# A change to a kernel

A Trainium2 kernel in Tile. Each change is traced through the code before it is run; then its result is given, and at the end why.

## The inputs

From the reference program:

~~~python
D_MODEL = 1024
BATCH = 1
SEQ = 512
DEPTH = 2
HEAD_DIM = 64
A_HEADS = 4
B_HEADS = 6
C_Q_HEADS = 6
C_KV_HEADS = 2
C_GROUP = C_Q_HEADS // C_KV_HEADS
A_W = A_HEADS * HEAD_DIM
B_W = B_HEADS * HEAD_DIM
C_W = C_Q_HEADS * HEAD_DIM
C_KV_W = C_KV_HEADS * HEAD_DIM
Q_BLOCK = 128
BAND_BLOCK = 128
SWA_WINDOW = 128
DILATED_PATTERNS = ((128, 1), (512, 4), (2048, 16))
ROPE_THETA = 10000.0
RMS_EPS = 1e-6
SPLIT_SIZES = (A_W, A_W, A_W, A_HEADS, A_W,
               B_W, B_W, B_W, B_W,
               C_W, C_KV_W, C_KV_W, C_W,
               D_MODEL, D_MODEL, D_MODEL)
IN_COLS = sum(SPLIT_SIZES)
kernel_name = "hybrid_fox_dilated_swa_gated_block"
_drawn_inputs = setup_inputs
def setup_inputs(seed: int = 0) -> dict:
    key = jax.random.key(seed)
    ks = jax.random.split(key, 10)
    f32 = jnp.float32
    x = jax.random.normal(ks[0], (BATCH, SEQ, D_MODEL), f32)
    norm_g = 1.0 + 0.05 * jax.random.normal(ks[1], (DEPTH, D_MODEL), f32)
    w_in = jax.random.normal(ks[2], (DEPTH, D_MODEL, IN_COLS), f32) * D_MODEL ** -0.5
    b_forget = 2.5 + 0.5 * jax.random.normal(ks[3], (DEPTH, A_HEADS), f32)
    sinks = 0.5 * jax.random.normal(ks[4], (DEPTH, C_Q_HEADS), f32)
    w_br_a = jax.random.normal(ks[5], (DEPTH, A_W, D_MODEL), f32) * A_W ** -0.5
    w_br_b = jax.random.normal(ks[6], (DEPTH, B_W, D_MODEL), f32) * B_W ** -0.5
    w_br_c = jax.random.normal(ks[7], (DEPTH, C_W, D_MODEL), f32) * C_W ** -0.5
    w_out = jax.random.normal(ks[8], (DEPTH, D_MODEL, D_MODEL), f32) * D_MODEL ** -0.5
    final_norm_g = 1.0 + 0.05 * jax.random.normal(ks[9], (D_MODEL,), f32)
    return {"x": x, "norm_g": norm_g, "w_in": w_in, "b_forget": b_forget, "sinks": sinks,
            "w_br_a": w_br_a, "w_br_b": w_br_b, "w_br_c": w_br_c, "w_out": w_out,
            "final_norm_g": final_norm_g}
def setup_inputs(seed=0):
    import zlib
    import numpy as np
    out = dict(_drawn_inputs(seed))
    spreads = {}
    factors = {'norm_g': 2.834, 'sinks': 8.0}
    for name, (base, spread) in spreads.items():
        noise = np.random.default_rng([zlib.crc32(name.encode()), seed]).standard_normal(out[name].shape)
        drawn = base * np.exp(spread * noise) if base else spread * noise
        out[name] = __import__('jax').numpy.asarray(drawn.astype(out[name].dtype))
    for name, factor in factors.items():
        out[name] = (out[name] * factor).astype(out[name].dtype)
    return out
~~~

## The kernel

This version passes the check below. Parts that the changes do not touch are left out, as marked.

~~~python
from contextlib import ExitStack
import concourse.bass as bass
import concourse.tile as tile
from concourse import mybir
from concourse._compat import with_exitstack
F32 = mybir.dt.float32
F32R = mybir.dt.float32r
I32 = mybir.dt.int32
AF = mybir.ActivationFunctionType
ALU = mybir.AluOpType
P = 128
S = 512
D = 1024
L = 2
KT = 8
HD = 64
EPS = 1e-6
BIG = 1e30
COL = dict(qa=0, ka=256, va=512, fa=768, za=772, qb=1028, kb=1412, vb=1796, zb=2180,
           qc=2564, kc=2948, vc=3076, zc=3204, ga=3588, gb=4612, gc=5636)
NBR = (2, 3, 3)
CH = 520
URG = 200
LATE = (0, 1, 2, 3, 4, 5, 7, 6)
RING = 7
RINGH = 10
def _chunks():
    out = []
    for l in range(L):
        for k in range(KT):
            out.append((("v", l, k), 512))
        for j in range(4):
            out.append((("f", l, j), 520))
        cols = []
        for n, w in (("qa", 2), ("ka", 2), ("za", 2), ("qb", 3), ("kb", 3), ("zb", 3),
                     ("qc", 3), ("kc", 1), ("zc", 3), ("ga", 8), ("gb", 8), ("gc", 8)):
            cols += [COL[n] + P * i for i in range(w)]
        for c in cols:
            for h in range(2):
                out.append((("u", l, c, h), 512))
        for br in range(3):
            for i in range(8):
                out.append((("p", l, br, i), P * NBR[br]))
        for e in range(8):
            for h in range(2):
                out.append((("o", l, e, h), 512))
    return out
def _offsets():
    off, at = {}, 0
    for key, n in _chunks():
        off[key] = (at, n)
        at += P * n
    return off, at
@with_exitstack
def tile_trunk(ctx: ExitStack, tc: tile.TileContext, xT, wpk, gT, gfT, bfg, snk,
               mask_a, mask_b, mask_c, ident_d, upper_d, cos_d, sin_d, out):
    nc = tc.nc
    off, _ = _offsets()
    sb = ctx.enter_context(tc.tile_pool(name="sb", bufs=1))
    pp = ctx.enter_context(tc.tile_pool(name="pp", bufs=1, space=bass.MemoryType.PSUM))
    uid = [0]
    def T(shape, dt, tag, bufs=1):
        uid[0] += 1
        return sb.tile(shape, dt, tag=tag, name=f"{tag}_{uid[0]}", bufs=bufs)
    def PS(tag, bufs):
        uid[0] += 1
        return pp.tile([P, S], F32, tag=tag, name=f"{tag}_{uid[0]}", bufs=bufs)
    def mm_bank():
        return PS("mm", 3)
    def att_bank():
        return PS("att", 4)
    def pv_bank():
        return PS("pv", 1)
    def tmp():
        return T([P, S], F32, "tmp", 7)
    def y_slot(n, dt=F32R):
        return T([P, CH], dt, f"y{n}")[:, :S]
    def rd(ap):
        return ap.bitcast(F32)
    def const(src, shape, tag):
        t = T(shape, F32, tag)
        nc.sync.dma_start(t, src)
        return t
    g_sb = T([P, L, KT], F32, "g")
    nc.scalar.dma_start(g_sb, gT)
    x1d = tc.dram_tile([P, KT, S], F32, name="x1d")
    ones = T([P, 1], F32, "ones")
    nc.vector.memset(ones, 1.0)
    items = []
    def urgent(fn):
        def run():
            with tc.high_priority(URG):
                fn()
        return run
    def step(pe, chunks=()):
        items.append((list(chunks), pe))
    def do(*fns):
        for fn in fns:
            if fn is not None:
                items.append((None, fn))
    def mm3(ps, wh, wl, xh, xl, first, last, part=False):
        nc.tensor.matmul(ps, wh, xh, start=first, stop=False, skip_group_check=part)
        nc.tensor.matmul(ps, wh, xl, start=False, stop=False, skip_group_check=part)
        nc.tensor.matmul(ps, wl, xh, start=False, stop=last, skip_group_check=part)
    def unit(l, col):
        return [("u", l, col, h) for h in range(2)]
    def run_unit(HL, xh, xl, order=tuple(range(KT))):
        ps = mm_bank()
        for k in order:
            wh, wl = HL[k // 4]
            c = (k % 4) * P
            mm3(ps, wh[:, c:c + P], wl[:, c:c + P], xh[k], xl[k], k == order[0], k == order[-1])
        return ps
    XH, XL = [None] * KT, [None] * KT
    st = {}
    def split_x(x, l, k, parts=1):
        XH[k] = T([P, S], F32R, f"xh{k}")
        XL[k] = T([P, S], F32R, f"xl{k}")
        g = g_sb[:, l, k:k + 1]
        w = S // parts
        for c in range(0, S, w):
            c = slice(c, c + w)
            nc.scalar.activation(XH[k][:, c], x[:, c], AF.Copy, scale=g)
        for c in range(0, S, w):
            c = slice(c, c + w)
            nc.vector.scalar_tensor_tensor(XL[k][:, c], x[:, c], g, rd(XH[k][:, c]),
                                           op0=ALU.mult, op1=ALU.subtract)
    def square_sum(x, k):
        if k == 0:
            st["acc"] = T([P, S], F32, "ys", 2)
            nc.scalar.activation(st["acc"], x, AF.Square)
        else:
            sq = tmp()
            nc.scalar.activation(sq, x, AF.Square)
            eng = nc.vector if k == KT - 1 else nc.gpsimd
            eng.tensor_tensor(st["acc"], st["acc"], sq, op=ALU.add)
    def rms_pe(_, tbs=range(4), accs=("acc",)):
        ps = st["ss"] = pv_bank()
        for n, tb in enumerate(tbs):
            for j, a in enumerate(accs):
                nc.tensor.matmul(ps[:, tb:tb + 1], st[a][:, n * P:(n + 1) * P], ones,
                                 start=j == 0, stop=j == len(accs) - 1)
    def rms_post(tbs=range(4)):
        c = slice(tbs[0], tbs[-1] + 1)
        v, t, vh = (T([P, 4], F32, n)[:, c] for n in ("rv", "rt", "rh"))
        seed = T([P, 4], I32, "r0")[:, c]
# ... lines 147 to 157 left out
    def rms_root(tbs):
        c = slice(tbs[0], tbs[-1] + 1)
        v, t, y = (T([P, 4], F32, n)[:, c] for n in ("rv", "rt", "rh"))
        st["r"] = T([P, 4], F32, "r")
        ss = st["ss"][:, c]
        nc.scalar.activation(y, ss, AF.Sqrt, scale=1.0 / D, bias=st["eps"])
        nc.vector.tensor_scalar(v, ss, -0.5 / D, -0.5 * EPS, op0=ALU.mult, op1=ALU.add)
        nc.vector.reciprocal(y, y)
        nc.vector.tensor_tensor(t, y, y, op=ALU.mult)
        nc.vector.tensor_tensor(t, t, v, op=ALU.mult)
        nc.vector.scalar_tensor_tensor(st["r"][:, c], t, 1.5, y, op0=ALU.add, op1=ALU.mult)
    def root_warm():
        st["eps"] = T([P, 1], F32, "eps")
        nc.vector.memset(st["eps"], EPS)
        nc.scalar.activation(T([P, 1], F32, "warm"), ones, AF.Sqrt)
    def rbc_pe(_, tbs=range(4)):
        ps = st["rb"] = pv_bank()
        for n, tb in enumerate(tbs):
            nc.tensor.transpose(ps[:, n * P:(n + 1) * P],
                                st["r"][:, tb:tb + 1].to_broadcast([P, P]), st["ident"])
    def rbc_post():
        rbc = st["rbc"] = T([P, S], F32, "rbc")
        nc.scalar.copy(rbc, st["rb"])
    def v_item(l, k):
        def pe(HL):
            if k == 0:
                st["vb"] = [att_bank() for _ in range(4)]
            wh, wl = HL[0]
            for tb in range(4):
                xh, xl = XH[k][:, tb * P:(tb + 1) * P], XL[k][:, tb * P:(tb + 1) * P]
                ps = st["vb"][tb]
                nc.tensor.matmul(ps, xh, wh[:, :S], start=k == 0, stop=False)
                nc.tensor.matmul(ps, xh, wl[:, :S], start=False, stop=False)
                nc.tensor.matmul(ps, xl, wh[:, :S], start=False, stop=k == KT - 1)
        step(pe, [("v", l, k)])
    def vbc_evac():
        st["VB"] = []
        for tb in range(4):
            t = T([P, 8, P], F32R, f"vb{tb}")
            ps = st["vb"][tb].rearrange("p (h d) -> p h d", h=8)
            r = st["r"][:, tb:tb + 1]
            nc.scalar.activation(t[:, :, :HD], ps, AF.Copy, scale=r)
            nc.vector.scalar_tensor_tensor(t[:, :, HD:], ps, r, rd(t[:, :, :HD]),
                                           op0=ALU.mult, op1=ALU.subtract)
            st["VB"].append(t)
    def va_item(l):
        W = 260
        def one(HL, tb, ps):
            n = 0
            for j in range(4):
                wh, wl = HL[j]
                for kk in range(2):
                    k = 2 * j + kk
                    xh, xl = XH[k][:, tb * P:(tb + 1) * P], XL[k][:, tb * P:(tb + 1) * P]
                    w = slice(kk * W, (kk + 1) * W)
                    nc.tensor.matmul(ps[:, :W], xh, wh[:, w], start=k == 0, stop=False)
                    nc.tensor.matmul(ps[:, :W], xh, wl[:, w], start=False, stop=False)
                    nc.tensor.matmul(ps[:, :W], xl, wh[:, w], start=False, stop=k == KT - 1)
        def pe(HL):
            st["va"] = []
            for tb in range(4):
                ps = att_bank() if tb == 3 else mm_bank()
                one(HL, tb, ps)
                st["va"].append(ps)
        def post():
            st["VA"] = []
            f = st["f"] = T([P, 4, 4], F32, "f")
            for tb in range(4):
                t = T([P, 4, P], F32R, f"va{tb}")
                ps = st["va"][tb]
                p3 = ps[:, :256].rearrange("p (h d) -> p h d", h=4)
                r = st["r"][:, tb:tb + 1]
                nc.vector.scalar_tensor_tensor(f[:, tb, :], ps[:, 256:260], r,
                                               st["bf"][:, 4 * l:4 * l + 4],
                                               op0=ALU.mult, op1=ALU.add)
                nc.scalar.activation(t[:, :, :HD], p3, AF.Copy, scale=r)
                nc.vector.scalar_tensor_tensor(t[:, :, HD:], p3, r, rd(t[:, :, :HD]),
                                               op0=ALU.mult, op1=ALU.subtract)
                st["VA"].append(t)
            e = T([P, 4, 4], F32, "fe")
            nc.scalar.activation(e, f, AF.Abs)
            nc.scalar.activation(e, e, AF.Exp, scale=-1.0)
            nc.scalar.activation(e, e, AF.Ln, bias=1.0)
            lf = st["lf"] = T([P, 4, 4], F32, "lf")
            nc.vector.scalar_tensor_tensor(lf, f, 0.0, e, op0=ALU.min, op1=ALU.subtract)
        return pe, post, [("f", l, j) for j in range(4)]
    def cum_pe(_):
        ps = st["cu"] = pv_bank()
        lf = st["lf"]
        o3 = ps[:, 0:16].rearrange("p (b h) -> p b h", b=4)
        nc.tensor.matmul(ps[:, 0:16], st["upper"], lf.rearrange("p b h -> p (b h)"),
                         start=True, stop=False)
        ob = ones.to_broadcast([P, P])
        for b in range(3):
            n = 3 - b
            nc.tensor.matmul(o3[:, b + 1:4, :], ob, lf[:, b:b + 1, :].to_broadcast([P, n, 4]),
                             start=False, stop=b == 2)
    def cum_post():
        c8 = T([P, 16], F32, "c8")
        ch = T([P, 16], F32R, "ch")
        cc = st["cc"] = T([P, 16, 2], F32, "cc")
        nc.vector.tensor_scalar(c8, st["cu"][:, 0:16], -8.0, None, op0=ALU.mult)
        nc.vector.tensor_copy(ch, c8)
        nc.vector.tensor_copy(cc[:, :, 0], rd(ch))
        nc.vector.tensor_tensor(cc[:, :, 1], c8, rd(ch), op=ALU.subtract)
    def crow_prep(p):
        cb = st["cb"] = T([P, 4, P], F32, "tmp", 7)
        cc = st["cc"].rearrange("p (b h) t -> p b h t", b=4)
        c4 = cb.rearrange("p b (w r) -> p b w r", w=4)
        for n, h in ((0, 2 * p + 1), (2, 2 * p)):
            nc.vector.tensor_copy(c4[:, :, n:n + 2, :],
                                  cc[:, :, h, :].unsqueeze(3).to_broadcast([P, 4, 2, 32]))
    def crow_item(p):
        def pe(_):
            ps = st["cr"] = mm_bank()
            for tb in range(4):
                nc.tensor.transpose(ps[:, tb * P:(tb + 1) * P], st["cb"][:, tb, :], st["ident"])
        def post():
            ps = st["cr"]
            nc.scalar.copy(st["K2", 2 * p][HD:, :], ps[HD:, :])
            nc.scalar.copy(st["K2", 2 * p + 1][:HD, :], ps[:HD, :])
        return pe, post
    def qk_tile():
        return T([P, S], F32R, "qk", 12)
    def plain(ps):
        t = tmp()
        nc.vector.tensor_tensor(t, ps, st["rbc"], op=ALU.mult)
        return t
    def rope_1(ps):
        x, sw, t = plain(ps), tmp(), tmp()
        for a, b in ((0, 32), (32, 0), (64, 96), (96, 64)):
            nc.sync.dma_start(sw[a:a + 32, :], x[b:b + 32, :])
        nc.gpsimd.tensor_tensor(t, x, st["cos"], op=ALU.mult)
        return t, sw
    def rope_2(t, sw):
        nc.vector.tensor_tensor(sw, sw, st["sin"], op=ALU.mult)
        nc.vector.tensor_tensor(t, t, sw, op=ALU.add)
    def q_fill(t, h, aug):
        for o in range(2):
            a, b = slice(HD * o, HD * o + HD), slice(HD - HD * o, 2 * HD - HD * o)
            q = st["QS", h + o] = qk_tile()
            if aug:
                q2 = st["Q2", h + o] = qk_tile()
                nc.gpsimd.memset(rd(q2[b, :]), 1.0 / 32)
            nc.scalar.copy(q[a, :], t[a, :])
            nc.vector.tensor_tensor(q[b, :], t[a, :], rd(q[a, :]), op=ALU.subtract)
            if aug:
                nc.scalar.copy(q2[a, :], t[a, :])
    def k_fill(t, h, aug):
        for o in range(2):
            a, b = slice(HD * o, HD * o + HD), slice(HD - HD * o, 2 * HD - HD * o)
            kh = st["KH", h + o] = qk_tile()
            k2 = st["K2", h + o] = qk_tile()
            nc.scalar.copy(kh[a, :], t[a, :])
            nc.vector.tensor_tensor(k2[a, :], t[a, :], rd(kh[a, :]), op=ALU.subtract)
            nc.scalar.copy(kh[b, :], t[a, :])
            if not aug:
                nc.gpsimd.tensor_tensor(k2[b, :], t[a, :], rd(kh[a, :]), op=ALU.subtract)
    def qk_item(l, kind, n, h):
# ... lines 317 to 319 left out
        def pe(HL):
            d["ps"] = run_unit(HL, XH, XL)
        def p1():
            if rope:
                d["t"], d["sw"] = rope_1(d["ps"])
            else:
                d["t"] = plain(d["ps"])
        def p2():
            fill(d["t"], h, True)
        def p3():
            rope_2(d["t"], d["sw"])
            fill(d["t"], h, False)
        return unit(l, COL[kind] + P * n), pe, p1, None if rope else p2, p3 if rope else None
    def z_item(l, kind, n, pair):
        d = {}
        def pe(HL):
            d["ps"] = run_unit(HL, XH, XL)
        def p1():
            zr = d["zr"] = tmp()
            nc.vector.scalar_tensor_tensor(zr, d["ps"], 0.25, st["rbc"], op0=ALU.mult, op1=ALU.mult)
            sz = st["sz", pair] = T([P, S], F32, "sz", 2)
            nc.scalar.activation(sz, zr, AF.Tanh, scale=2.0)
        def p2():
            sz = st["sz", pair]
            nc.vector.scalar_tensor_tensor(sz, sz, 1.0, d["zr"], op0=ALU.add, op1=ALU.mult)
        return unit(l, COL[kind] + P * n), pe, p1, p2, None
    NSB = (2, 2, 3, 4)
    def s_item(l, h):
        d = {}
        band = h >= 10
        def pe(_):
# ... lines 351 to 355 left out
            def blk(ps, i, a, n):
                qs = slice(i * P, (i + 1) * P)
                nc.tensor.matmul(ps, q[:, qs], kh[:, a:a + n], start=True, stop=False)
                nc.tensor.matmul(ps, q2[:, qs], k2[:, a:a + n], start=False, stop=True)
# ... lines 360 to 375 left out
        def post():
            pt = st["P", h] = T([P, 1280], F32, "P", 2)
            ng = T([P, 4], F32, "ng", 2)
            den = T([P, 4], F32, "den", 2)
            at = 0
            blks = []
            for i in range(4):
                n = d["ps"][i].shape[-1]
                if band:
                    m = st["mc"][:, 256 - n:256]
                    init = st["nsnk"][:, l * 6 + h - 10:l * 6 + h - 9]
                else:
                    m = st["ma" if h < 4 else "mb"][:, 384 - P * i:512]
                    init = 3.0e38
                pb = pt[:, at:at + n]
                nc.vector.tensor_tensor_reduce(pb, d["ps"][i], m, -0.125, init, ALU.add, ALU.min,
                                               accum_out=ng[:, i:i + 1])
                nc.scalar.activation(pb, pb, AF.Exp, bias=ng[:, i:i + 1], scale=-1.0,
                                     accum_out=den[:, i:i + 1])
                blks.append(pb)
                at += n
            es = None
            if band:
                es = T([P, 4], F32, "es", 2)
                nc.scalar.activation(es, ng, AF.Exp, bias=st["snk"][:, l * 6 + h - 10:l * 6 + h - 9])
            d["x"] = (den, es, blks)
        def scale():
            den, es, blks = d["x"]
            if True:
                if band:
                    nc.vector.tensor_tensor(den, den, es, op=ALU.add)
                nc.vector.reciprocal(den, den)
                for i in range(4):
                    nc.vector.tensor_scalar(blks[i], blks[i], den[:, i:i + 1], None, op0=ALU.mult)
        return pe, post, scale
    def t_item(h):
        d = {}
        band = h >= 10
        def pe(_):
            pt = st["P", h]
            def tr(ps, c, src):
                nc.tensor.transpose(ps[:, c * P:(c + 1) * P], pt[:, src * P:(src + 1) * P], st["ident"])
            if band:
                b0, b1 = att_bank(), att_bank()
                diag = lambda i: 0 if i == 0 else 2 * i
                prev = lambda i: 2 * i - 1
                for c, s in enumerate((diag(3), diag(1), prev(2))):
                    tr(b0, c, s)
# ... lines 424 to 437 left out
        def post():
            for bk, n, o in d["bk"]:
                hh = st["PH"][:, o:o + n]
                nc.scalar.copy(hh, bk[:, :n])
                nc.vector.tensor_tensor(st["PL"][:, o:o + n], bk[:, :n], rd(hh), op=ALU.subtract)
        return pe, post
    def pv_item(l, h, pair):
        d = {}
        band = h >= 10
        def pe(_):
            ps = d["ps"] = pv_bank()
            if h < 4:
                v = [st["VA"][j][:, h, :] for j in range(4)]
            else:
                n = h - 4 if not band else 6 + (h - 10) // 3
                v = [st["VB"][j][:, n, :] for j in range(4)]
            if band:
                plan = ((0, 768, 0, 256), (2, 512, 256, 256), (1, 256, 128, 256), (3, 0, 256, 256))
            else:
                plan = ((0, 896, 0, 512), (1, 256, 128, 384), (2, 640, 256, 256), (3, 0, 256, 256))
            for w, src in enumerate((st["PH"], st["PL"])):
                for m, (j, o, q, n) in enumerate(plan):
                    nc.tensor.matmul(ps[:, q:q + n], v[j], src[:, o:o + n],
                                     start=w == 0 and m == 0, stop=w == 1 and m == 3)
        o = h % 2
        def copy():
            yl = d["yl"] = tmp()
            nc.scalar.copy(yl[:HD, :], d["ps"][HD:, :])
        def plus():
            if o == 0:
                st["ys"] = T([P, S], F32, "ys", 2)
            nc.vector.tensor_tensor(st["ys"][HD * o:HD * o + HD, :], d["ps"][:HD, :], d["yl"][:HD, :], op=ALU.add)
        def rest():
            ys = st["ys"]
            nc.vector.tensor_tensor(ys, ys, st["sz", pair], op=ALU.mult)
            if pair < 6:
                yh, yo = (y_slot((2 * pair + w) % 10) for w in range(2))
            else:
                yh, yo = (T([P, S], F32R, f"va{2 * pair - 12 + w}") for w in range(2))
            nc.scalar.copy(yh, ys)
            nc.vector.tensor_tensor(yo, ys, rd(yh), op=ALU.subtract)
            st["Y", pair] = (yh, yo)
        return pe, copy, plus, rest if o else None
    HT = S // 2
    T0, T1 = slice(0, HT), slice(HT, S)
    def sum_places(k):
        if k < 2:
            return tuple(T([P, 8, P], F32R, f"vb{2 * k + w}").rearrange("p h d -> p (h d)") for w in range(2))
        if k == 2:
            return st["PH"][:, P:P + 1024], st["PL"][:, P:P + 1024]
        return tuple(T([P, 1280], F32R, "P", 2)[:, :1024] for _ in range(2))
    def sums_load(l, *ks):
        def run():
            src = xT if l == 0 else x1d
            for k in ks:
                for kk in (k, k + 4):
                    t = st["xa", kk] = tmp()
                    nc.sync.dma_start(t, src[:, kk, :])
        return run
    def sums(l, k):
        def run():
            a, b = st["xa", k], st["xa", k + 4]
            for kk, t in ((k, a), (k + 4, b)):
                nc.scalar.activation(t, t, AF.Copy, scale=g_sb[:, l, kk:kk + 1])
            u, v = tmp(), tmp()
            nc.vector.tensor_tensor(u[:, T0], a[:, T1], b[:, T1], op=ALU.add)
            nc.vector.tensor_tensor(u[:, T1], u[:, T0], a[:, T0], op=ALU.subtract)
            nc.vector.tensor_tensor(v[:, T0], a[:, T0], a[:, T1], op=ALU.subtract)
            nc.vector.tensor_tensor(v[:, T1], b[:, T0], u[:, T1], op=ALU.subtract)
            h, lo = sum_places(k)
            for n, w in ((0, u), (1, v)):
                c = slice(n * S, n * S + S)
                nc.scalar.copy(h[:, c], w)
                nc.vector.tensor_tensor(lo[:, c], w, rd(h[:, c]), op=ALU.subtract)
            st["SH", k], st["SL", k] = h, lo
        return run
    def m_item(l, br, i):
        base = (0, 2, 5)[br]
        d = {}
        def pe(HL):
            d["g"] = run_unit(HL, XH, XL)
            ps = d["p"] = mm_bank()
            wh, wl = HL[2]
            n = NBR[br]
            for kk in range(n):
                yh, yo = st["Y", base + kk]
                mm3(ps, wh[:, kk * P:(kk + 1) * P], wl[:, kk * P:(kk + 1) * P], yh, yo,
                    kk == 0, kk == n - 1)
        def p1():
            gr = d["gr"] = tmp()
            nc.vector.tensor_tensor(gr, d["g"], st["rbc"], op=ALU.mult)
            nc.scalar.activation(gr, gr, AF.Tanh, scale=0.5)
        def p2():
            gr = d["gr"]
            if br == 0:
                m = st["M", i] = T([P, S], F32, "mg", 8)
                nc.vector.scalar_tensor_tensor(m, gr, 1.0, d["p"], op0=ALU.add, op1=ALU.mult)
                return
            m = st["M", i]
            nc.vector.scalar_tensor_tensor(gr, gr, 1.0, d["p"], op0=ALU.add, op1=ALU.mult)
            nc.vector.tensor_tensor(m, m, gr, op=ALU.add)
        return unit(l, COL["g" + "abc"[br]] + P * i) + [("p", l, br, i)], pe, p1, p2, None
    def pair_steps(l, br, i, last=False):
        base = (0, 2, 5)[br]
        n = NBR[br]
        d = {}
        now = urgent if br == 2 else (lambda fn: fn)
        def A(half, tok):
            return lambda k: (XH[k + 4 * half][:, tok], XL[k + 4 * half][:, tok])
        def Sm(m):
            c = slice((m - 1) * HT, m * HT)
            return lambda k: (st["SH", k][:, c], st["SL", k][:, c])
        def prod(bank, form, xf):
            def pe(HL):
                new = bank not in d
                if new:
                    d[bank] = att_bank()[:, :HT]
                wh, wl = HL[0]
                for k in range(4):
                    c = slice(k * P, (k + 1) * P)
                    xh, xl = xf(k)
                    mm3(d[bank], wh[:, c], wl[:, c], xh, xl, new and k == 0, k == 3,
                        bank != "c")
            step(pe, [("w", l, br, i, form)])
        def branch(u):
            def pe(HL):
                ps = d["p", u] = mm_bank()
                wh, wl = HL[0]
                for kk in range(n):
                    yh, yo = st["Y", base + kk]
                    mm3(ps, wh[:, kk * P:(kk + 1) * P], wl[:, kk * P:(kk + 1) * P], yh, yo,
                        kk == 0, kk == n - 1)
            step(pe, [("p", l, br, i + u)])
        def norm(u, c):
            def run():
                gr = d["g", u][:, c]
                nc.vector.tensor_tensor(gr, gr, st["rbc"][:, c], op=ALU.mult)
            return run
        def gate(u, c):
            def run():
                gr = d["g", u][:, c]
                nc.scalar.activation(gr, gr, AF.Tanh, scale=0.5)
            return run
        def merge(u, c):
            def run():
                gr = d["g", u][:, c]
                m = st["M", i + u][:, c]
                nc.vector.scalar_tensor_tensor(gr, gr, 1.0, d["p", u][:, c], op0=ALU.add, op1=ALU.mult)
                nc.vector.tensor_tensor(m, m, gr, op=ALU.add)
                if br < 2:
                    return
                if ("MH", i + u, l) not in d:
                    d["MH", i + u, l] = True
                    pair = []
                    for w in range(2):
                        q = 2 * (i + u) + w
                        pair.append(qk_tile() if q < 12 else y_slot(q - 8))
                    st["MH", i + u], st["ML", i + u] = pair
                mh, ml = st["MH", i + u][:, c], st["ML", i + u][:, c]
                nc.scalar.copy(mh, m)
                nc.vector.tensor_tensor(ml, m, rd(mh), op=ALU.subtract)
            return run
        def start():
            d["e"], d["e5"] = tmp(), tmp()
            d["g", 0], d["g", 1] = tmp(), tmp()
        def e1():
            start()
            nc.scalar.copy(d["e"][:, T0], d["a"])
        def c11():
            nc.vector.tensor_tensor(d["g", 0][:, T0], d["c"], d["e"][:, T0], op=ALU.add)
            norm(0, T0)()
        def e5():
            nc.scalar.copy(d["e5"][:, T0], d["b"])
        def e2():
            nc.scalar.copy(d["e"][:, T1], d["a"])
        def c12():
            nc.vector.tensor_tensor(d["g", 1][:, T0], d["b"], d["e"][:, T1], op=ALU.add)
        def c22():
            nc.vector.tensor_tensor(d["g", 1][:, T1], d["a"], d["e5"][:, T0], op=ALU.add)
            norm(1, slice(0, S))()
            gate(1, slice(0, S))()
        def c21():
            nc.vector.tensor_tensor(d["g", 0][:, T1], d["a"], st["rbc"][:, T1], op=ALU.mult)
            gate(0, T1 if last else slice(0, S))()
        prod("a", 0, A(0, T0))
        do(now(e1))
        prod("c", 1, A(1, T0))
        do(now(c11))
        prod("b", 2, Sm(1))
        do(now(e5))
        prod("a", 3, Sm(2))
        do(now(e2))
        branch(0)
        if last:
            do(now(gate(0, T0)), now(merge(0, T0)))
        prod("b", 4, Sm(4))
        do(now(c12))
        prod("a", 5, Sm(3))
        do(now(c22))
        branch(1)
        do(now(merge(1, slice(0, S))))
        prod("a", 6, A(1, T1))
        do(now(c21))
        do(now(merge(0, T1 if last else slice(0, S))))
    def load_res(e):
        t = st["xr", e] = T([P, S], F32, "sz", 2)
        nc.sync.dma_start(t, xT[:, e, :])
    def o_item(e):
        d = {}
        def pe(HL):
            if e == 0:
                load_res(0)
                load_res(1)
            d["ps"] = run_unit(HL, [st["MH", i] for i in range(8)], [st["ML", i] for i in range(8)], LATE)
        def post():
            x1 = tmp()
            nc.vector.tensor_tensor(x1, d["ps"], st["xr", e], op=ALU.add)
            if e + 2 < 8:
                load_res(e + 2)
            nc.sync.dma_start(x1d[:, e, :], x1)
            split_x(x1, 1, e)
            square_sum(x1, e)
        step(pe, [("o", 0, e, h) for h in range(2)])
        do(post)
    def load_half(n):
        hf, e = divmod(n, 8)
        t = st["xr", n] = T([P, S], F32, "sz", 2)[:, :HT]
        nc.sync.dma_start(t, x1d[:, e, hf * HT:(hf + 1) * HT])
    def last_item(hf, e):
        d = {}
        n = 8 * hf + e
        tok = slice(hf * HT, (hf + 1) * HT)
        def pe(HL):
            if n == 0:
                load_half(0)
                load_half(1)
            if hf == 0:
                st["WO", e] = HL
            ps = mm_bank()[:, :HT]
            for k in LATE:
                wh, wl = st["WO", e][k // 4]
                c = (k % 4) * P
                mm3(ps, wh[:, c:c + P], wl[:, c:c + P], st["MH", k][:, tok], st["ML", k][:, tok],
                    k == LATE[0], k == LATE[-1])
            d["ps"] = ps
        def post():
            if hf == 0:
                st["X2", e] = T([P, S], F32, "mg", 8)
            x2 = st["X2", e][:, tok]
            nc.vector.tensor_tensor(x2, d["ps"], st["xr", n], op=ALU.add)
            if n + 2 < 16:
                load_half(n + 2)
            acc = f"acc{hf}"
            if e == 0:
                st[acc] = T([P, S], F32, "ys", 2)[:, :HT]
                nc.scalar.activation(st[acc], x2, AF.Square)
            else:
                sq = tmp()[:, :HT]
                nc.scalar.activation(sq, x2, AF.Square)
                if e < KT - 1:
                    nc.vector.tensor_tensor(st[acc], st[acc], sq, op=ALU.add)
                else:
                    st[f"sq{hf}"] = sq
            nc.scalar.activation(x2, x2, AF.Copy, scale=st["gf"][:, e:e + 1])
        step(pe, [("o", L - 1, e, h) for h in range(2)] if hf == 0 else ())
        do(post)
    def store_half(hf):
        rbc = T([P, S], F32, "rbc")[:, :HT]
        nc.scalar.copy(rbc, st["rb"][:, :HT])
        for g in range(4):
            o = tmp()
            for j in range(2):
                e = 2 * g + j
                x2 = st["X2", e][:, hf * HT:(hf + 1) * HT]
                ot = o[:, j * HT:(j + 1) * HT]
                if e in (5, 7):
                    nc.gpsimd.tensor_tensor(ot, x2, rbc, op=ALU.mult)
                else:
                    nc.vector.tensor_tensor(ot, st["rb"][:, :HT], x2, op=ALU.mult)
            nc.sync.dma_start(out[:, hf, 2 * g:2 * g + 2, :], o.rearrange("p (e t) -> p e t", e=2))
    def last_projection():
# ... lines 719 to 723 left out
        for e in range(8):
            last_item(1, e)
            if e == 1:
                step(lambda _: rms_pe(_, h0, ("acc0", "sq0")))
                do(lambda: rms_root(h0))
            if e == 3:
                step(lambda _: rbc_pe(_, h0))
                do(lambda: store_half(0))
        step(lambda _: rms_pe(_, h1, ("acc1", "sq1")))
        do(lambda: rms_root(h1))
        step(lambda _: rbc_pe(_, h1))
        do(lambda: store_half(1))
    xs = [T([P, S], F32, "mg", 8) for _ in range(KT)]
    def solo(item):
        ch, pe, p1, p2, p3 = item
        step(pe, ch)
        do(p1, p2, p3)
    def layer(l):
        if l == 0:
            for k in range(KT):
                v_item(0, k)
        pe, post, ch = va_item(l)
        step(rms_pe)
        do(rms_post, vbc_evac)
        step(pe, ch)
        do(post)
        step(rbc_pe)
        do(rbc_post)
        def K(kind, n, h):
            return qk_item(l, kind, n, h)
        def Z(kind, n, pair):
            return z_item(l, kind, n, pair)
        def M(br, i):
            return m_item(l, br, i)
        qa = K("qa", 0, 0)
        step(qa[1], qa[0])
        step(cum_pe)
        do(cum_post, lambda: crow_prep(0), qa[2], qa[3])
        solo(K("ka", 0, 0))
        cr = crow_item(0)
        step(cr[0])
        do(cr[1])
        solo(Z("za", 0, 0))
        plan = {
            "b-1": [("qa", 1, 2)],
            "b0": [("ka", 1, 2)],
            "a1": [("za", 1, 1)],
            "b1": [("qb", 0, 4)],
            "a2": [("kb", 0, 4)],
            "b2": [("qb", 1, 6)],
            "a3": [("kb", 1, 6)],
            "b3": [("zb", 0, 2)],
            "a4": [("qb", 2, 8)],
            "b4": [("zb", 1, 3)],
            "a5": [("kb", 2, 8)],
            "b5": [(0, 0)],
            "a6": [(0, 1)],
            "b6": [("kc", 0, 100)],
            "a7": [("qc", 0, 10)],
            "b7": [(0, 2)],
            "a8": [("zb", 2, 4)],
            "b8": [("qc", 1, 12)],
            "a9": [("qc", 2, 14)],
            "b9": [(0, 3)],
            "a10": [(0, 4)],
            "b10": [("zc", 0, 5)],
            "a11": [(0, 5)],
            "b11": [],
            "a12": [(0, 6)],
            "b12": [],
            "a13": [("zc", 1, 6)],
            "b13": [],
            "a14": [("zc", 2, 7)],
            "b14": [],
            "a15": [(0, 7)],
            "b15": [],
            "a16": [(1, 0)],
            "b16": [(1, 1)],
        }
        def items_of(slot):
            out = []
            for p in plan[slot]:
                if len(p) == 2:
                    out.append(M(*p))
                else:
                    out.append((Z if p[0][0] == "z" else K)(*p))
            return out
        a3, b_prev, v_prev = [], [], None
        for h in range(17):
            A = items_of(f"a{h}") if h else []
            B = items_of(f"b{h}")
            if h:
                tpe, tpost = t_item(h - 1)
                vpe, vcopy, vplus, vrest = pv_item(l, h - 1, (h - 1) // 2)
                step(tpe)
                do(tpost, v_prev)
                for it in b_prev:
                    do(it[2], it[3])
                if h == 1:
                    do(cr[1])
                do(*a3)
                for it in A:
                    step(it[1], it[0])
                step(vpe)
                v_prev = vrest
            else:
                spe, spost, sscale = s_item(l, 0)
                step(spe)
                do(spost, sscale)
                solo(items_of("b-1")[0])
            if h < 15:
                spe, spost, sscale = s_item(l, h + 1)
                step(spe)
            do(*[it[2] for it in A])
            if h:
                do(vcopy, vplus)
            if h < 15:
                do(spost)
            do(*[it[3] for it in A])
            if h < 15:
                do(sscale)
            if h == 15:
                do(sums_load(l, 3))
            if h == 16:
                do(sums(l, 3), sums_load(l, 2), vrest, sums(l, 2), sums_load(l, 0))
            do(*[it[4] for it in b_prev])
            a3 = [it[4] for it in A]
            if h == 0:
                do(lambda: crow_prep(1))
            for n, it in enumerate(B):
                step(it[1], it[0])
                if n + 1 < len(B):
                    do(it[2], it[3])
                    it = B[n] = it[:2] + (None, None) + it[4:]
            b_prev = B
            if h == 0:
                cr = crow_item(1)
                step(cr[0])
        for it in b_prev:
            do(it[2], it[3])
        do(sums(l, 0), sums_load(l, 1))
        solo(M(1, 2))
        do(sums(l, 1))
        solo(M(1, 3))
        for br, i in ((1, 4), (1, 6), (2, 0), (2, 2), (2, 4), (2, 6)):
            last = (br, i) == (2, 6)
            if l == 1 and last:
                do(lambda: ctx.enter_context(tc.manual_schedule()))
            pair_steps(l, br, i, last)
        if l + 1 < L:
            o_item(0)
            for e in range(1, 8):
                o_item(e)
                v_item(1, e - 1)
            v_item(1, 7)
        else:
            last_projection()
    for l in range(L):
        layer(l)
    seq = [c for it in items for c in it[0] or ()]
    where = {key: i for i, key in enumerate(seq)}
    raw, hl, busy = {}, {}, {}
    ptr = dict(load=0, split=0, used=0)
    LAST_O = ("o", L - 1)
    PAIRS = [k[2:4] for k in seq if k[0] == "w" and k[1] == 0 and k[4] == 0]
    def is_plain(key):
        return key[:2] in (("v", 0), ("f", 0), LAST_O)
    def block(key):
        o, w = off[key]
        return bass.AP(tensor=wpk.tensor, offset=wpk.offset + o, ap=[[w, P], [1, w]]), w
    def quarters(key):
        _, l, br, u, _ = key
        c = [COL["g" + "abc"[br]] + P * (u + w) for w in range(2)]
        return dict(B11=("u", l, c[0], 0), B12=("u", l, c[1], 0), B22=("u", l, c[1], 1), B21=("u", l, c[0], 1))
    def raw_slots(key):
        if key[0] == "w":
            n = PAIRS.index(key[2:4])
            if key[2:4] <= (2, 0):
                return ["qk"] * 4, ("p", key[1], 1, 0)
            return ([f"y{m}" for m in ((2, 3, 8, 9) if key[3] != 4 else (4, 5, 6, 7))],
                    ("p", key[1], 1, 7))
        if key[0] == "v":
            return [f"y{key[2]}"], None
        if key[0] == "f":
            return [f"y{(8 + key[2]) % 10}"], None
        n = (2 * key[2] + key[3]) % 8
        return [f"xh{n}" if n < 4 else f"xl{n - 4}"], ("w", key[1], 2, 6, 0)
    def free(tags, since):
        if since is not None and where[since] >= ptr["used"]:
            return False
        return all(t == "qk" or busy.get(t, -1) < ptr["split"] for t in tags)
    def places(key):
        n = 2 * key[2] + key[3] if key[:2] == LAST_O else 0
        h = T([P, CH], F32R, "wh", RINGH) if n < 10 else None
        if n < RING:
            return h, None
        if n < 10:
            return h, T([P, S], F32R, f"va{n - 7}")
        t = T([P, 2 * S], F32R, f"vb{n - 10}") if n < 14 else T([P, 1280], F32R, "P", 2)
        return t[:, :S], t[:, S:2 * S]
    def load(n):
        while ptr["load"] < min(n, len(seq)):
            i = ptr["load"]
            key = seq[i]
            if is_plain(key) or key[0] == "w" and key[4] == 0:
                tags, since = raw_slots(key)
                if not free(tags, since):
                    return
                src = quarters(key) if key[0] == "w" else {None: key}
                for tag, (name, k) in zip(tags, src.items()):
                    ap, w = block(k)
                    t = (T([P, S], F32, "qk", 12) if tag == "qk" else
                         T([P, CH if tag[0] == "y" else S], F32, tag))
                    raw[key[:4], name] = t
                    busy[tag] = i if name is None else i + 8
# ... lines 939 to 945 left out
    def source(key):
        if key[0] != "w":
            return raw.pop((key[:4], None))
        b11, b12, b21, b22 = (raw[key[:4], n][:, :S] for n in ("B11", "B12", "B21", "B22"))
        a, b, o = {2: (b12, b11, b11), 3: (b22, b11, b11), 5: (b22, b12, b12), 6: (b21, b11, b21)}[key[4]]
        nc.vector.tensor_tensor(o, a, b, op=ALU.subtract)
        return o
    def split_to(n):
        while ptr["split"] < min(n, ptr["load"]):
            i = ptr["split"]
            key = seq[i]
            h, lo = hl[i]
            if lo is None:
                lo = T([P, CH], F32R, "wl", RING)
            hl[i] = (h, lo)
            if is_plain(key) or key[0] == "w" and key[4] in (2, 3, 5, 6):
                w = S if key[0] == "w" else off[key][1]
                r = source(key)
                (nc.vector.tensor_copy if i == 0 else nc.scalar.copy)(h[:, :w], r[:, :w])
                eng = nc.gpsimd if key[:2] == LAST_O and key[3] == 0 else nc.vector
                eng.tensor_tensor(lo[:, :w], r[:, :w], rd(h[:, :w]), op=ALU.subtract)
            else:
                k = key if key[0] != "w" else quarters(key)[{0: "B11", 1: "B21", 4: "B22"}[key[4]]]
                ap, w = block(k)
                nc.scalar.activation(lo[:, :w], rd(h[:, :w]), AF.Copy, scale=-1.0)
                nc.gpsimd.dma_start(lo[:, :w], ap, accum_op=ALU.add)
            ptr["split"] += 1
    warm = T([P, 1], F32, "warm")
    nc.scalar.activation(warm, ones, AF.Exp)
    cold = T([P, S], F32R, "qk", 12)
    nc.vector.memset(rd(cold), 0.0)
    ps = pv_bank()
    for _ in range(10):
        nc.tensor.matmul(ps, cold[:, :P], cold, start=True, stop=True)
    for k in range(KT):
        nc.sync.dma_start(xs[k], xT[:, k, :])
        load(min(k + 1, 5))
    split_x(xs[0], 0, 0, 2)
    split_to(1)
    split_x(xs[1], 0, 1)
    split_to(2)
    square_sum(xs[0], 0)
    nsnk = st["nsnk"] = T([P, 6 * L], F32, "nsnk")
    st["PH"] = T([P, 1408], F32R, "PH")
    st["PL"] = T([P, 1408], F32R, "PL")
    def load_consts():
        st["ident"] = const(ident_d, [P, P], "ident")
        st["cos"] = const(cos_d, [P, S], "cos")
        st["sin"] = const(sin_d, [P, S], "sin")
        st["upper"] = const(upper_d, [P, P], "upper")
        st["bf"] = const(bass.AP(tensor=bfg.tensor, offset=bfg.offset, ap=[[0, P], [1, 4 * L]]), [P, 4 * L], "bf")
        st["snk"] = const(bass.AP(tensor=snk.tensor, offset=snk.offset, ap=[[0, P], [1, 6 * L]]), [P, 6 * L], "snk")
        st["ma"] = const(mask_a, [P, S], "ma")
        st["mb"] = const(mask_b, [P, S], "mb")
        st["mc"] = const(mask_c, [P, 256], "mc")
        st["gf"] = const(gfT, [P, KT], "gf")
    pos = 0
    for n, (chunks, fn) in enumerate(items):
        if chunks is None:
            fn()
            continue
        end = pos + len(chunks)
        load(end)
        split_to(end)
        assert ptr["split"] >= end, seq[pos]
        fn([hl.pop(i) for i in range(pos, end)])
        ptr["used"] = end
        if n < KT - 1:
            if n + 2 < KT:
                split_x(xs[n + 2], 0, n + 2)
            square_sum(xs[n + 1], n + 1)
        if n == 4:
            load_consts()
            nc.vector.tensor_scalar(nsnk, st["snk"], -1.0, None, op0=ALU.mult)
            nc.gpsimd.memset(rd(st["PH"][:, :P]), 0.0)
            nc.gpsimd.memset(rd(st["PL"][:, :P]), 0.0)
        load(pos + RINGH if n > 4 else pos + 8)
        split_to(pos + RING)
        pos = end
def _consts():
    import numpy as np
    q = np.arange(P)[:, None]
    dist = 384 + q - np.arange(S)[None, :]
    f = np.float32
    ma = np.where(dist >= 0, 0.0, -BIG).astype(f)
# ... lines 1031 to 1035 left out
    ang = inv[:, None] * np.arange(S, dtype=f)[None, :]
    c, s = np.cos(ang), np.sin(ang)
    cos = np.concatenate([c, c, c, c]).astype(f)
    sin = np.concatenate([-s, s, -s, s]).astype(f)
    return dict(mask_a=ma, mask_b=mb, mask_c=mc, ident=np.eye(P, dtype=f),
                upper=np.triu(np.ones((P, P), f)), cos=cos, sin=sin)
def _pack(w_in, w_br, w_out):
    import numpy as np
    off, total = _offsets()
    flat = np.empty(total, w_in.dtype)
    def block(a):
        n, c = a.shape[0] // P, a.shape[1]
        return a.reshape(n, P, c).transpose(1, 0, 2).reshape(-1)
    for key, (o, n) in off.items():
        kind, l = key[:2]
        if kind == "v":
            r = slice(P * key[2], P * key[2] + P)
            a = np.concatenate([w_in[l, r, COL["vb"]:COL["vb"] + 384], w_in[l, r, COL["vc"]:COL["vc"] + 128]], 1)
        elif kind == "f":
# ... lines 1055 to 1063 left out
def kernel(x, norm_g, w_in, b_forget, sinks, w_br_a, w_br_b, w_br_c, w_out, final_norm_g):
# ... lines 1065 to 1070 left out
    arrays = dict(
        xT=x[0].T.reshape(KT, P, S).transpose(1, 0, 2),
        wpk=_pack(w_in, (w_br_a, w_br_b, w_br_c), w_out),
        gT=norm_g.reshape(L, KT, P).transpose(2, 0, 1),
        gfT=final_norm_g.reshape(KT, P).T,
        bfg=b_forget.reshape(-1),
        snk=sinks.reshape(-1),
# ... lines 1078 to 1081 left out
    for name, a in arrays.items():
        a = _np.ascontiguousarray(a)
        feed[f"in_{name}_dram"] = a
        args.append(nc.dram_tensor(f"in_{name}_dram", a.shape, mybir.dt.from_np(a.dtype), kind="ExternalInput").ap())
    args.append(nc.dram_tensor("out_0_dram", (P, 2, KT, S // 2), F32, kind="ExternalOutput").ap())
# ... lines 1087 to 1092 left out
~~~

## The check

Each version is built for the chip and then run in the instruction-level simulator with its race detector on. The run must end, and the outputs must be finite and agree with the reference within bounds. A version can fail by a data race, a semaphore race, a deadlock, NaN or inf, wrong values, a read of memory that it has not written, or a refusal by the build. The simulator fills memory that was never written with NaN and refuses most reads of bytes that still belong to an earlier tile. Tile gives a tile its slot at its first write; tiles of one tag take their slots in the order in which the code first writes them, while other ready work may be reordered; a deadlock over slots is found when the kernel is built. The race detector takes semaphore waits and drains, with what follows from them, as order. Queue order serves between TensorE's matmuls and transposes, except in the row-tile case below; on another engine it does not order a compute instruction's write after an earlier compute instruction's read, whatever the distance. It also counts as data races, when nothing orders them, two engines on one PSUM bank and 32-partition quadrant, reads included; two matmuls from different row tiles of one tiling mode into one bank and quadrant; and two Pool instructions in which different Q7 cores both read or both write the same 16 partitions, the cores being counted from each operand's start partition. A wait on an engine's compute instruction covers its earlier compute instructions. Most reads of SBUF or PSUM bytes last written under another tensor's name are refused, padding included.

## Change 1, to the kernel above

~~~diff
--- before.py
+++ after.py
@@ -22,8 +22,8 @@
 CH = 520
 URG = 200
 LATE = (0, 1, 2, 3, 4, 5, 7, 6)
-RING = 7
-RINGH = 10
+RING = 6
+RINGH = 8
 def _chunks():
     out = []
     for l in range(L):
@@ -471,7 +471,7 @@
             ys = st["ys"]
             nc.vector.tensor_tensor(ys, ys, st["sz", pair], op=ALU.mult)
             if pair < 6:
-                yh, yo = (y_slot((2 * pair + w) % 10) for w in range(2))
+                yh, yo = (y_slot(2 * pair + w) for w in range(2))
             else:
                 yh, yo = (T([P, S], F32R, f"va{2 * pair - 12 + w}") for w in range(2))
             nc.scalar.copy(yh, ys)
@@ -776,29 +776,29 @@
             "a4": [("qb", 2, 8)],
             "b4": [("zb", 1, 3)],
             "a5": [("kb", 2, 8)],
-            "b5": [(0, 0)],
-            "a6": [(0, 1)],
+            "b5": [],
+            "a6": [(0, 0)],
             "b6": [("kc", 0, 100)],
             "a7": [("qc", 0, 10)],
-            "b7": [(0, 2)],
+            "b7": [],
             "a8": [("zb", 2, 4)],
-            "b8": [("qc", 1, 12)],
-            "a9": [("qc", 2, 14)],
-            "b9": [(0, 3)],
-            "a10": [(0, 4)],
-            "b10": [("zc", 0, 5)],
-            "a11": [(0, 5)],
-            "b11": [],
-            "a12": [(0, 6)],
+            "b8": [],
+            "a9": [("qc", 1, 12)],
+            "b9": [],
+            "a10": [(0, 1)],
+            "b10": [],
+            "a11": [("zc", 0, 5)],
+            "b11": [("qc", 2, 14)],
+            "a12": [(0, 2)],
             "b12": [],
             "a13": [("zc", 1, 6)],
             "b13": [],
-            "a14": [("zc", 2, 7)],
+            "a14": [(0, 3)],
             "b14": [],
-            "a15": [(0, 7)],
+            "a15": [("zc", 2, 7)],
             "b15": [],
-            "a16": [(1, 0)],
-            "b16": [(1, 1)],
+            "a16": [(0, 4)],
+            "b16": [(0, 5)],
         }
         def items_of(slot):
             out = []
@@ -862,10 +862,10 @@
         for it in b_prev:
             do(it[2], it[3])
         do(sums(l, 0), sums_load(l, 1))
-        solo(M(1, 2))
+        solo(M(0, 6))
         do(sums(l, 1))
-        solo(M(1, 3))
-        for br, i in ((1, 4), (1, 6), (2, 0), (2, 2), (2, 4), (2, 6)):
+        solo(M(0, 7))
+        for br, i in ((1, 0), (1, 2), (1, 4), (1, 6), (2, 0), (2, 2), (2, 4), (2, 6)):
             last = (br, i) == (2, 6)
             if l == 1 and last:
                 do(lambda: ctx.enter_context(tc.manual_schedule()))
@@ -899,7 +899,7 @@
         if key[0] == "w":
             n = PAIRS.index(key[2:4])
             if key[2:4] <= (2, 0):
-                return ["qk"] * 4, ("p", key[1], 1, 0)
+                return ["qk"] * 4, ("p", key[1], 0, 4)
             return ([f"y{m}" for m in ((2, 3, 8, 9) if key[3] != 4 else (4, 5, 6, 7))],
                     ("p", key[1], 1, 7))
         if key[0] == "v":
~~~

### Trace

1. Hunks in order.
   - `RING` 7 to 6 and `RINGH` 10 to 8: slot counts of tags `wl` and `wh`, the look-ahead in `load`/`split_to`, and the `n < RING` test in `places`.
   - `y_slot((2*pair+w) % 10)` loses the modulo: pair 5 moves from `y0`,`y1` to new tags `y10`,`y11`.
   - The plan spreads M(0,i) later, and moves `qc` 1, `qc` 2 and the `zc` items.
   - M(0,6) and M(0,7) run solo after the loop, and (1,0), (1,2) become pair steps.
   - The `since` key of the qk raw blocks becomes `("p", l, 0, 4)`.

2. Space.
   - `wl` and `wh` tiles are 520*4 = 2080 bytes; three fewer give back 6240.
   - `y10`,`y11` add 4160.
   - In `places`, n=6 now misses `n < RING` and takes `T([P, S], F32R, f"va{n - 7}")`, tag `va-1`, which exists nowhere else: +2048.
   - The sum is 4160 + 2048 - 6240 = -32 bytes, so the kernel does not grow.
   - The odd name is only a dictionary tag; `va-1` is written by the `lo` subtract of its split before the projection reads it.

3. y tags: does a raw load or an MH tile land on a live Y?
   - Pair 0 is y0,y1; pair 1 y2,y3; pair 2 y4,y5; pair 3 y6,y7; pair 4 y8,y9; pair 5 y10,y11.
   - Raw blocks of (2,2) and (2,6) use y2,3,8,9, and (2,4) uses y4..7, both after `("p", l, 1, 7)` is used. By then branches 0 and 1 are finished.
   - MH q=12..15 go to y4..7 at (2,6), after the raw pair (2,4).
   - Branch 2 reads pair 5 in y10,y11, which no raw load names. This also suits M(0,7) coming after the loop, since pair 0 is no longer displaced. Nothing fails here.

4. Plan timing: are Q tiles and gates ready?
   - `("qc",1,12)` at a9: its `p3` sits in `a3` and runs at h=10. s_item(12) is issued at h=11, so QS 12 exists.
   - `("qc",2,14)` at b11: `p1` runs at the start of h=12 and `p3` at its end through `b_prev`. s_item(14) is issued at h=13.
   - `zc` 0 at a11 writes sz 5, and pair 5's `rest` runs at h=13. `zc` 1 at a13 serves `rest` at h=15. `zc` 2 at a15 serves `rest` at h=16.
   - `sz` has two slots: pair 4's is done at h=11, pair 5's at h=13, pair 6's at h=15, so the new writes find a slot.
   - M(0,0) at a6 needs pairs 0 and 1, complete by h=5. M(0,i) for i=0..7 is set at a6, a10, a12, a14, a16, b16 and the two solos, and merge (1,0) comes later. Every consumer has its producer.

5. Pair steps and raw slots.
   - (1,0) and (1,2) satisfy `key[2:4] <= (2, 0)`, so four qk tiles each.
   - `("p", l, 0, 4)` is used at a16, after the last s_item at h=14, so the qk tiles of the heads have all their readers already in the code.
   - A pair consumes 9 chunks; with 8 of look-ahead, at most two pairs (8 of 12 qk slots) are open.
   - `busy = i + 8` is the index of form 6 in the sequence 0,1,2,3,p,4,5,p,6. The (2,6) load comes 18 chunks after (2,2), so the `free` test passes and the assertion is met.

6. Rings in ordinary use.
   - After a step, `load(pos + 8)` leaves chunks pos..pos+7 traced in 8 `wh` slots, and `split_to(pos + 6)` leaves six `wl`. The largest step, va_item, needs 4 chunks.
   - Chunk pos+8 is first written after chunk pos is consumed by an already traced matmul. The steady ring turns.

7. Rings at the last projection. `places` says `h = T([P, CH], F32R, "wh", RINGH) if n < 10 else None`, with n = 2*e + half. The literal 10 did not change.
   - n=0..9, that is e=0..4, ask for ten `wh` tiles. `RINGH` is now 8.
   - Are these tiles consumed at once, as in step 6? `last_item(0, e)` does `st["WO", e] = HL`, and `last_item(1, e)` passes no chunks and multiplies `st["WO", e][k // 4]` again. So every weight tile of e has a second reader in the second half.

8. Slots by hand.
   - The `wh` tiles of the preceding (2,6) chunks are released once its matmuls run.
   - Then e=0 takes two slots, e=1 two, e=2 two, e=3 two: eight slots hold n=0..7.
   - For e=4, n=8 is first written in `split_to` by `nc.scalar.copy(h[:, :w], r[:, :w])`. In tag order it needs a slot freed by one of n=0..7; the first to be freed would be n=0.
   - Tile n=0 is released only after all its accessors, among them the matmuls of `last_item(1, 0)`.
   - In the passing version all ten tiles have a slot of their own, which is why both halves can read them there.

9. Could `last_item(1, 0)` run before `last_item(0, 4)` and free the slot?
   - Its output is `mm_bank()[:, :HT]`, tag `mm` with three slots, first written in code order. The bank of (1,0) comes after those of (0,4) to (0,7).
   - The bank of (0,4) gets its first write from a matmul that reads k=0..3 from n=8, the blocked tile.
   - Layer 1 from its last pair onward is also inside `tc.manual_schedule()`, so nothing suggests a reordering.
   - The opening lines of `last_projection` are left out. The printed loop `for e in range(8): last_item(1, e)` holds no `last_item(0, e)`, and it issues `rms_pe` over `acc0` and `sq0` after e=1, which needs `sq0` from `last_item(0, 7)`. All first-half items therefore stand before the printed loop or at least before its e=1 sums.
   - The circle: copy of n=8 waits for the release of n=0; the release waits for matmuls of (1,0); those wait for (0,4); (0,4) waits for the copy of n=8.

10. The `lo` side of the same step.
   - n=0..5 use six `wl` slots, exactly `RING`; n=6 uses `va-1`, n=7..9 use va0..va2, n=10..13 use the `vb` tags and n=14,15 the `P` tiles.
   - No `lo` tile is short, so only `wh` is over-subscribed.

11. Weighing. The y renaming, the plan, the new pair steps and the byte total all hold. The one fault is certain on every schedule: ten `wh` tiles live through both halves of the last projection in eight slots. It is a slot cycle, which the build detects before any value is computed. No race or refusal for space is seen ahead of it. The forecast is a deadlock.

Verdict before the run: it deadlocks (chance of passing: 4 in 100).

### Result

The version deadlocked.

~~~text
DeadlockException: Deadlock detected!
Tile wh_1821_9316 (needed by I-9365, InstTensorCopy from kernel.py::964) is waiting for a slot of tag 'wh' of pool 'sb' (bufs=8); all of that tag's slots are held by wh_1782_9111, wh_1785_9130, wh_1789_9148, wh_1794_9173, wh_1797_9192, wh_1801_9211, wh_1806_9235, wh_1813_9277.
Tile sz_1835_9371 (needed by I-9372, InstDMACopy from kernel.py::665) is waiting for a slot of tag 'sz' of pool 'sb' (bufs=2); all of that tag's slots are held by sz_1817_9284, sz_1827_9328.
If the tiles on a line above must be live at the same time, raise bufs= for their tag or give some of them another tag.
  line 1087, in kernel: with _tile.TileContext(nc) as tc:
~~~

## Trying a fix

Steps 7 to 9 found it: wh_1821_9316 is n=8, refused because eight tiles, wh_1782_9111 to wh_1813_9277, hold bufs=8; the sz line follows. n=8 and n=9 need idle homes: y10, y11. The same literal slip made step 2's `va-1`; `RING` sends n=6..9 to va0..va3.

~~~diff
--- before.py
+++ after.py
@@ -915,9 +915,10 @@
     def places(key):
         n = 2 * key[2] + key[3] if key[:2] == LAST_O else 0
-        h = T([P, CH], F32R, "wh", RINGH) if n < 10 else None
+        h = (T([P, CH], F32R, "wh", RINGH) if n < RINGH else
+             T([P, CH], F32R, f"y{n + 2}") if n < 10 else None)
         if n < RING:
             return h, None
         if n < 10:
-            return h, T([P, S], F32R, f"va{n - 7}")
+            return h, T([P, S], F32R, f"va{n - RING}")
         t = T([P, 2 * S], F32R, f"vb{n - 10}") if n < 14 else T([P, 1280], F32R, "P", 2)
         return t[:, :S], t[:, S:2 * S]
~~~

n=0..7 fill the eight `wh` slots. y10 and y11 last held pair 5, and va0 to va3 pairs 6 and 7; the final reader of all is branch 2 at (2,6), ahead of these writes. No tag is added, and dropping `va-1` takes the space sum from -32 to -2080 bytes. What remains is a later slot circle or race that the build never reached; none shows in the printed lines. Chance of passing: 90 in 100.

The patched version passed the check.

The run confirms that the eight `wh` slots, the `y10`, `y11` homes and the `RING` index pass together; the patched version was not run on a chip. The patch cures the slot cycle and keeps every hunk of the change, including `RINGH = 8`. What it gives up is that n=8 and n=9 now wait for pair 5's readers. Whether `va-1` alone would have passed was not tested. The literal 10 in `places` remains, tied to `y{n + 2}`.

## Why change 1 failed

Tiles of one tag that must be live together need that many slots, or homes under other tags. The rule is in the message's own advice on `bufs=` and in the check's account of slots. In the first kernel `RINGH = 10` matched the literal in `n < 10`, so each of the ten tiles kept for the second half had a slot of its own. The wait on `sz` went away with the first one, so it was a consequence.

On a chip. The build stops while the instructions are being ordered, so no program exists and nothing reaches a chip.

The trace in hindsight. The forecast was right, and by the real cause. Steps 7 and 8 decided it. Step 9 closed the escape through the three `mm` banks, but placed the first-half items partly by inference, since the opening of `last_projection` is left out; the message supports that placing. One detail of step 1 is false, without effect on the forecast: of the `zc` items only 0 and 2 move, and `zc` 1 stays at a13. The message confirms the eight holders. The failing run said nothing of steps 3 to 5 on values and races; the patched version passed with those hunks in place, which supports them. The trace did not foresee the second line, the wait on `sz`.

To carry over. When a ring constant shrinks, search for literals that assumed its old value and count the tiles of that tag that a later phase keeps for a second read, rather than only the look-ahead of the steady loop.
